# A change to a kernel

A Trainium2 kernel in raw Bass. Each change is traced through the code before it is run; then its result is given, and at the end why.

## The inputs

From the reference program:

~~~python
D_MODEL = 2048
BATCH = 1
SEQ = 256
DEPTH = 1
CHUNK = 64
N_MIXERS = 2
N_RWKV = (DEPTH + N_MIXERS - 1) // N_MIXERS
N_MAMBA = DEPTH // N_MIXERS
RWKV_HEAD = 64
RWKV_HEADS = D_MODEL // RWKV_HEAD
LORA_DECAY = 96
LORA_ICLR = 96
LORA_VALUE = 64
LORA_GATE = 256
GN_EPS = 64e-5
SSM_INNER = 2 * D_MODEL
SSM_HEAD = 64
SSM_HEADS = SSM_INNER // SSM_HEAD
SSM_GROUPS = 8
SSM_HPG = SSM_HEADS // SSM_GROUPS
SSM_STATE = 128
SSM_CONV = 4
SSM_BC = SSM_GROUPS * SSM_STATE
SSM_CONV_DIM = SSM_INNER + 2 * SSM_BC
SSM_PROJ = SSM_INNER + SSM_CONV_DIM + SSM_HEADS
FFN_HIDDEN = 5504
FFN_CONV = 3
RMS_EPS = 1e-6
N_MOD = 6
ATTN_WIDTH = D_MODEL // 2
HEAD_DIM = 64
N_Q_HEADS = ATTN_WIDTH // HEAD_DIM
N_KV_HEADS = 2
GROUP = N_Q_HEADS // N_KV_HEADS
KV_WIDTH = N_KV_HEADS * HEAD_DIM
WINDOW = 128
BLOCK = 128
RNN_WIDTH = D_MODEL - ATTN_WIDTH
RNN_HEAD_DIM = 128
N_RNN_HEADS = RNN_WIDTH // RNN_HEAD_DIM
MIX_WIDTH = ATTN_WIDTH + RNN_WIDTH
D_FF = 4 * D_MODEL
EPS = 1e-6
def setup_inputs(seed=0):
    out = dict(first_inputs(seed))
    for name, value in second_inputs(seed + 1).items():
        if name != "x":
            out[name + "_2"] = value
    return out
def setup_inputs(seed=0):
    import zlib
    import numpy as np
    out = dict(_drawn_inputs(seed))
    spreads = {}
    factors = {'rwkv_w1': 3.418,
     'rwkv_w2': 3.391,
     'rwkv_a0': 2.79,
     'rwkv_ln_b': 8.0,
     'ffn_conv_b': 8.0,
     'rnn_lb_logits_2': 8.0,
     'rnn_norm_gain_2': 2.827,
     'attn_sinks_2': 2.728,
     'attn_out_gain_2': 3.177}
    for name, (base, spread) in spreads.items():
        noise = np.random.default_rng([zlib.crc32(name.encode()), seed]).standard_normal(out[name].shape)
        drawn = base * np.exp(spread * noise) if base else spread * noise
        out[name] = jnp.asarray(drawn.astype(out[name].dtype))
    for name, factor in factors.items():
        out[name] = (out[name] * factor).astype(out[name].dtype)
    return out
~~~

## The kernel

This version passes the check below. Parts that the changes do not touch are left out, as marked.

~~~python
from contextlib import ExitStack
import numpy as np
import concourse.bass as bass
from concourse import mybir
ALU = mybir.AluOpType
ACT = mybir.ActivationFunctionType
AX = mybir.AxisListType.X
F32 = mybir.dt.float32
FR = mybir.dt.float32r
U32 = mybir.dt.uint32
P = 128
T = 256
D = 2048
ND = D // P
# ... lines 15 to 19 left out
NU = DFF // P
KAPPA = float(np.exp(-0.5))
# ... lines 22 to 27 stand in the diff
    ("norm_ffn_pre", 16), ("norm_ffn_post", 16), ("rwkv_mu", 96), ("rwkv_w0", 16), ("rwkv_a0", 16),
    ("rwkv_k_k", 16), ("rwkv_k_a", 16), ("rwkv_r_k", 16), ("rwkv_ln_w", 16), ("rwkv_ln_b", 16),
# ... lines 30 to 36 left out
    at, out = 0, {}
# ... lines 38 to 41 left out
VOFF, NVEC = offsets(VEC_FIELDS)
# ... lines 43 to 49 left out
        self.sem, self.n = sem, len(names)
# ... lines 51 to 61 left out
        self.groups, self.tile0 = groups, tile0
        self.first, self.end = groups[0][0]["number"], groups[-1][-1]["number"] + 1
# ... lines 64 to 68 left out
def two_blocks(nc, A):
    ctx = ExitStack()
    with ctx:
        def sem(name):
            return ctx.enter_context(nc.semaphore("s_" + name))
        def sb(stack, name, shape, dt=F32):
            return stack.enter_context(nc.sbuf_tensor(name, shape, dt))
        numbers = [0]
# ... lines 77 to 83 stand in the diff
                    for kc in range(8)]
        tiles_planned = [0]
# ... lines 86 to 106 left out
        def flat(gm):
            return [c for chunks in gm.groups for c in chunks]
        wr, wo_ = A["rwkv_w_rkv"], A["rwkv_w_o"][0]
        quads = [[(4 * g, 4)] for g in range(4)]
        g_r, g_k, g_v = (plan_gemm(wr[0, i], quads, list(range(ND))) for i in range(3))
# ... lines 112 to 132 left out
        g_p = plan_gemm(A["w_in_2"][0], segs, list(range(ND)))
        g_o2 = plan_gemm(A["w_out_2"][0], quads, list(range(ND)))
        g_m = []
        for q in range(4):
            segs = [[(i, 4)] for i in range(16 * q, 16 * q + 16, 4)]
            f1 = plan_gemm(A["w_up_2"][0], segs, list(range(ND)))
            g_m.append((f1, plan_gemm(A["w_down_2"][0], quads, list(range(16 * q, 16 * q + 16)))))
# ... lines 140 to 148 stand in the diff
        for n, c in enumerate(flat(g_o)):
            stream += [c]
        for n, c in enumerate([c for f1, f2 in g_f for c in flat(f1) + flat(f2)]):
            stream += [c] + ([rest.pop(0)] if rest and n % 6 == 5 else [])
        stream += flat(g_p)
        end_p = len(stream)
        stream += flat(g_o2)
        for f1, f2 in g_m:
            stream += flat(f1) + flat(f2)
        end_m = len(stream)
        place = {c["number"]: i for i, c in enumerate(stream) if c["kind"] == "w"}
# ... lines 160 to 166 stand in the diff
        s_first, s_x0, s_l1 = sem("first"), sem("x0"), sem("l1")
# ... lines 168 to 173 stand in the diff
        s_sq, s_sqmm, s_ms, s_rt, s_rc, s_bc, s_rst = (
            sem("sq"), sem("sqmm"), sem("ms"), sem("rt"), sem("rc"), sem("bc"), sem("rst"))
        s_nm, s_h, s_pad, s_sh, s_mix, s_lora, s_lo = (
            sem("nm"), sem("h"), sem("pad"), sem("sh"), sem("mix"), sem("lora"), sem("lo"))
        s_xh, s_xl = sem("xh"), sem("xl")
# ... lines 179 to 194 left out
        zV = Steps(sem("zV"), "mean var rec nrm add out".split())
# ... lines 196 to 207 left out
                   + [x for n in range(MASKED) for x in (f"L{n}_0", f"L{n}_1", f"e{n + 2}", f"q{n + 2}", f"k{n + 2}")]
                   + "q7 k7 og0 og1 og2 og3 rs rc fin0 fin1 fin2 fin3".split())
# ... lines 210 to 215 stand in the diff
                for ch in chunks:
                    if ch is chunks[-1]:
                        chunk_done[ch["number"]] = (s_tile, gm.base[g] + ch["width"] // P)
# ... lines 219 to 221 left out
        X = sb(ctx, "X", [P, ND, T])
        V = sb(ctx, "V", [P, NVEC])
        C = sb(ctx, "C", [P, NCST])
        MOD = sb(ctx, "MOD", [P, 96])
        BT = sb(ctx, "BT", [P, 96])
        SC = sb(ctx, "SC", [P, 16])
        GA = sb(ctx, "GA", [P, 16])
        GB = sb(ctx, "GB", [P, 16])
        OMKA = sb(ctx, "OMKA", [P, 16])
        STA = sb(ctx, "STA", [P, P])
        NV = sb(ctx, "NV", [P, 2])
        RST = sb(ctx, "RST", [P, T])
        MX = sb(ctx, "MX", [P, 4, T])
        XX = sb(ctx, "XX", [P, 3, T])
        R = sb(ctx, "R", [P, ND, T])
        pair_wt = ctx.enter_context(nc.psum_tensor("ps01", [P, 2, 512], F32))
        pair_q = ctx.enter_context(nc.psum_tensor("ps23", [P, 2, 512], F32))
        banks = [pair_wt[:, 0, :], pair_wt[:, 1, :], pair_q[:, 0, :], pair_q[:, 1, :]]
        pair_yu = ctx.enter_context(nc.psum_tensor("ps45", [P, 2, 512], F32))
        banks += [pair_yu[:, 0, :], pair_yu[:, 1, :]]
        banks += [ctx.enter_context(nc.psum_tensor(f"ps{i}", [P, 512], F32)) for i in range(6, 8)]
        RAW, ACC, WH, WL = {}, {}, {}, {}
# ... lines 244 to 251 left out
        HV = sb(st_a, "HV", [P, ND, T + 1])
        TH = sb(st_a, "TH", [96, T])
        AL = sb(st_a, "AL", [96, T])
        SG = sb(st_a, "SG", [P, 2, T])
# ... lines 256 to 266 stand in the diff
        st_r.close()
        st_raw.close()
        st_s = ExitStack()
# ... lines 270 to 317 left out
        sb(st_g, "clear_of_e", [P, 2576])
        weight_rings(st_g, "d")
# ... lines 320 to 325 stand in the diff
        VT = flat_r[:, 2560:2816].rearrange("p (n m) -> p n m", n=2)
        DIST = flat_r[:, 2816:3072]
        SM = flat_r[:, 3072:3200].rearrange("p (h n) -> p h n", h=16)
# ... lines 329 to 331 left out
        def vec(name, j=0, n=None):
            at, size = VOFF[name]
            return V[:, at + j:at + j + (size - j if n is None else n)]
# ... lines 335 to 337 left out
        ident, ones, blk = cst("ident"), cst("ones"), cst("blk")
# ... lines 339 to 348 left out
        def xa(k):
# ... lines 350 to 368 left out
        def barrier(e, tally, counted=True):
            if counted:
# ... lines 371 to 382 stand in the diff
        xx_done += [(s_sqmm, 2 * ND + j + 1) for j in range(ND)]
        mx_done += [(s_xn, ND + j // 2 * 2 + 2) for j in range(ND)]
        xx_done += [(s_sqmm, 3 * ND + j + 1) for j in range(ND)]
        xx_done += [(s_sqmm, 4 * ND + j + 1) for j in range(ND)]
        mx_done += [(s_h, ND + j + 1) for j in range(8)]
        xx_done += [(s_sqmm, 5 * ND + j + 1) for j in range(8)]
        mx_done += [(s_xn, 2 * ND + j // 2 * 2 + 2) for j in range(ND)]
        xx_done += [(s_sqmm, 5 * ND + 8 + j + 1) for j in range(ND)]
# ... lines 391 to 409 stand in the diff
        READER = {"z": (aA, "s1"), "a": (aA, "a1"), "n": (aV, "max"), "nb": (aV, "kkn"), "bt0": (aA, "bkt0"),
                  "bt1": (aA, "bkt1"), "g0": (aV, "gm0"), "g1": (aV, "gm1"), "g2": (aV, "gm2"), "g3": (aV, "gm3"),
# ... lines 412 to 479 left out
        b_banks = o_banks + [banks[7][:, :]]
        f_uses = []
        for (a, a_end), (f1, f2) in zip(thirds, g_f):
# ... lines 483 to 489 stand in the diff
        def acc_of(tag, piece):
            return ACC[tag][:, 0 if tag == "b" else piece % 2, :]
        slot_of, landed, seen = [], [], [0] * RAWN
# ... lines 493 to 498 left out
        def sync_program(sp):
            for tag, lo, hi, free in ring_of:
                if free:
                    sp.wait_ge(*free)
                for i in range(lo, hi):
# ... lines 504 to 510 stand in the diff
                        sp.dma_start(dst(RAW[tag], slot_of[i]), src).then_inc(s_raw[slot_of[i]], 16)
            for q in range(4):
                sp.wait_ge(s_xn, 3 * ND + 4 * q + 4)
                sp.dma_start(A["out"][:, 4 * q:4 * q + 4, :], X[:, 4 * q:4 * q + 4, :]).then_inc(s_out, 16)
            sp.wait_ge(s_out, 64)
        def tensor_program(pe):
            tally = Tally()
            at = [0]
            last7 = [None]
# ... lines 520 to 532 stand in the diff
                                           ones[:, 0:1], start=True, stop=True)
                        mm.then_inc(s_adamm, 1)
                        last7[0] = (s_mod, piece + 1)
            def walk(number):
                walk_to(place[number] + 1)
            def stat(stage, j, n):
                if j == 0:
                    take7()
                pe.wait_ge(s_sq, sq_at[stage] + j + 1)
                i = (xx_at[stage] + j) % 3
                for t in range(2):
                    mm = pe.matmul(banks[7][:, t:t + 1], XX[:, i, t * P:(t + 1) * P], ones[:, 0:1],
                                   start=(j == 0 and t == 0), stop=(j == n - 1), skip_group_check=True)
                mm.then_inc(s_sqmm, 1)
            def over_rows(stage):
                pe.wait_ge(s_rc, rms_no[stage] + 1)
                for t in range(2):
                    mm = pe.matmul(banks[7][:, t * P:(t + 1) * P], NV[:, t:t + 1].to_broadcast([P, P]), ident,
                                   start=True, stop=True)
                mm.then_inc(s_bc, 1)
                last7[0] = (s_rst, rms_no[stage] + 1)
            def rms(stage, n, first=0):
                for j in range(first, n):
                    stat(stage, j, n)
                over_rows(stage)
            def stat_behind(stage):
                def hook(g, ci, half):
# ... lines 560 to 562 left out
            def rows_in_second(stage):
                def hook(g, ci, half):
# ... lines 565 to 567 left out
            def gemm(gm, acts, ready, limit, stage=None, hook=None):
                for g, chunks in enumerate(gm.groups):
                    nt = n_tiles(gm, g)
                    for ci, ch in enumerate(chunks):
                        walk(min(ch["number"] + 2, limit - 1))
                        tag = tag_of(place[ch["number"]])
                        w, width = ch["number"] % WN, ch["width"]
                        pe.wait_ge(s_wl, ch["number"] + 1)
                        for kk_, k in enumerate(ch["ks"]):
                            if g == 0:
                                if stage:
                                    stat(stage, k, ND)
                                pe.wait_ge(*ready(k))
                            for t in range(nt):
                                i = gm.base[g] + t
                                if k == 0 and tile_before[i] is not None:
                                    pe.wait_ge(s_ev, tile_before[i] + 1)
                                o = kk_ * width + t * P
                                bank = banks[tile_bank[i]]
                                pe.matmul(bank[:, :], WH[tag][:, w, o:o + P], acts(k), start=(k == 0), stop=False)
                                last = k == chunks[-1]["ks"][-1]
                                mm = pe.matmul(bank[:, 0:T], WL[tag][:, w, o:o + P], acts(k)[:, 0:T],
                                               start=False, stop=last)
                                if last:
                                    mm.then_inc(s_tile, 1)
                            if hook and kk_ == 1 and len(ch["ks"]) == 4:
                                hook(g, ci, 0)
                        if ch is not chunks[-1]:
                            mm.then_inc(s_used, 1)
                        if hook:
                            hook(g, ci, 1)
# ... lines 599 to 614 left out
            def side(r):
                b = r + 1 if r < 7 else None
                e = r - 2 if r > 1 else None
                if b is not None:
# ... lines 619 to 621 left out
                    bank = take("a", b, "z")
# ... lines 623 to 626 left out
                    bank = take("a", b, "a")
# ... lines 628 to 644 left out
                    over_heads(take("a", b, "nb"), NS).then_inc(aP.sem, 1)
                yield
# ... lines 647 to 653 stand in the diff
                    mm.then_inc(s_adamm, 1)
# ... lines 655 to 659 left out
                if b is not None:
                    pe.wait_ge(*aV(b, "bk"))
                    for gg in range(2):
                        bank = take("a", b, f"bt{gg}")
# ... lines 664 to 668 left out
                    for gg in range(2):
                        bank = [take("a", b, f"g{2 * gg + h}") for h in range(2)]
# ... lines 671 to 678 left out
                if e is not None:
                    pe.wait_ge(s_lw1, 16 * e + 16)
                    bank = take("e", e, "g")
# ... lines 682 to 841 left out
            def hgrn():
# ... lines 843 to 882 left out
                for step in range(5):
                    if step < 4:
                        bank = o_banks[step % 3]
# ... lines 886 to 901 left out
            def beside_o2():
                behind = stat_behind("o2")
                def hook(g, ci, half):
# ... lines 905 to 912 left out
                    if g == 0 and ci == 3 and half:
                        pe.wait_ge(*gV(0, "fin3"))
                        last7[0] = gV(0, "fin3")
# ... lines 916 to 939 stand in the diff
                weave(stage_t(r) if r < 8 else None, stage_s(r - 1) if 0 < r < 9 else None, side(r))
            at[0] = end_s
            barrier(pe, tally)
# ... lines 943 to 947 left out
            for f1, f2 in g_f:
                gemm(f1, xb, lambda k: (s_xl, split_at["f"] + k + 1), lim)
                gemm(f2, fa, lambda k, done=done: (s_fl, done + k + 1), lim,
                     hook=stat_behind("f2") if f2 is g_f[-1][1] else None)
# ... lines 952 to 958 left out
            for f1, f2 in g_m:
                first, final = f1 is g_m[0][0], f2 is g_m[-1][1]
                gemm(f1, xd, lambda k: (s_xl, split_at["m"] + k + 1), lim, stage="m" if first else None,
                     hook=rows_in_second("m") if first else None)
                gemm(f2, fb, lambda k, done=done: (s_fl, done + k + 1), lim,
                     hook=stat_behind("m2") if final else None)
                done += 16
            rms("m2", ND, 12)
        def scalar_program(act):
            tally = Tally()
            at = [0]
            def walk(number):
                while at[0] <= place[number]:
                    i = at[0]
                    item = stream[i]
                    at[0] += 1
                    if item["kind"] == "w":
                        n, size, tag = item["number"], item["size"], tag_of(i)
                        act.wait_ge(*landed[i])
                        if n >= WN:
                            act.wait_ge(*chunk_done[n - WN])
                        act.activation(WH[tag][:, n % WN, 0:size], RAW[tag][:, slot_of[i], 0:size],
                                       ACT.Copy).then_inc(s_wh, 1)
# ... lines 982 to 995 left out
            def rms(stage, tiles, ready):
                for j, src in enumerate(tiles):
                    act.wait_ge(*ready(j))
                    square(stage, j, src)
                root(stage)
# ... lines 1001 to 1005 left out
            def squared_behind(stage, gm, n_pg):
                def hook(g, ci, ch):
# ... lines 1008 to 1021 left out
            def gemm(gm, limit, evac, hook=None, evac_first=()):
                for g, chunks in enumerate(gm.groups):
                    for ci, ch in enumerate(chunks):
                        walk(min(ch["number"] + 2, limit - 1))
                        last = ch is chunks[-1]
                        if last and g in evac_first:
                            evac(gm, g)
                        if hook:
                            hook(g, ci, ch)
                        if last and g not in evac_first:
                            evac(gm, g)
            def evac_to(dst):
                def evac(gm, g):
                    for t in range(n_tiles(gm, g)):
                        i = gm.base[g] + t
                        act.wait_ge(s_tile, i + 1)
                        act.activation(dst(gm, g, t), banks[tile_bank[i]][:, 0:T], ACT.Copy).then_inc(s_evh, 1)
                return evac
# ... lines 1040 to 1051 stand in the diff
                    for j in range(4 * ci, 4 * ci + 4):
                        xa_hi(which, j)
                return hook
            def prenorm(stage, dst, scale, bias):
                for j in range(ND):
                    i = (mx_at[stage] + j) % 4
                    act.wait_ge(s_nm, nm_at[stage] + j + 1)
# ... lines 1059 to 1061 left out
                    act.activation(dst(j)[:, 0:T], MX[:, i, :], ACT.Copy).then_inc(s_xh, 1)
# ... lines 1063 to 1294 left out
            act.dma_start(V[:, :], A["vecs"]).then_inc(s_first, 16)
            act.dma_start(C[:, :], A["csts"]).then_inc(s_first, 16)
            act.dma_start(X[:, :, :], A["x"]).then_inc(s_x0, 16)
# ... lines 1298 to 1318 stand in the diff
            gemm(g_v, g_v.end, evac_to(to_v))
            barrier(act, tally)
# ... lines 1321 to 1323 left out
            barrier(act, tally)
            lim = g_p.end
            for j in range(ND):
                act.activation(XB[:, j, 0:T], R[:, j, :], ACT.Copy).then_inc(s_xh, 1)
# ... lines 1328 to 1334 stand in the diff
            for f1, f2 in g_f:
                for g, chunks in enumerate(f1.groups):
# ... lines 1337 to 1340 left out
                    for t in range(2 * nt):
# ... lines 1342 to 1345 left out
                        act.activation(UT[:, u, 2:T + 2], banks[tile_bank[i]][:, 0:T], ACT.Copy).then_inc(s_evh, 1)
                    if n_val:
                        act.wait_ge(s_fl, n_val)
                    for t in range(2 * nt):
# ... lines 1350 to 1352 left out
                        act.activation(CVR[:, u, :], UT[:, u, 2:T + 2], ACT.Identity,
                                       scale=V[:, cwo + 172 + tile:cwo + 172 + tile + 1],
# ... lines 1355 to 1384 left out
            for f1, f2 in g_m:
                for g, chunks in enumerate(f1.groups):
# ... lines 1387 to 1398 left out
                    for t in range(4):
                        act.wait_ge(s_y0, n_um + t + 1)
                        act.activation(FB[:, 4 * g + t, 0:T], UM[:, (n_um + t) % 4, :], ACT.Copy).then_inc(s_fh, 1)
# ... lines 1402 to 1406 left out
        def vector_program(dve):
            tally = Tally()
            at = [0]
            unread = []
            def ada_finish():
# ... lines 1412 to 1419 stand in the diff
                j = 2 * kc + k
# ... lines 1421 to 1427 stand in the diff
                    if piece > 1:
                        dve.wait_ge(s_adamm, piece if tag == "b" else piece - 1)
                    dve.tensor_scalar(acc, src, SC[:, j:j + 1], None, ALU.mult).then_inc(s_ada, 1)
            def walk_to(end):
                while at[0] < end:
                    i = at[0]
                    item, slot, tag = stream[i], slot_of[i], tag_of(i)
                    at[0] += 1
                    if i % 2:
                        ada_finish()
                    if item["kind"] == "w":
                        n, size = item["number"], item["size"]
                        dve.wait_ge(s_wh, n + 1)
                        dve.tensor_tensor(WL[tag][:, n % WN, 0:size], RAW[tag][:, slot, 0:size],
# ... lines 1442 to 1448 stand in the diff
            def walk(number):
                walk_to(place[number] + 1)
            def root_mean(stage, n):
                ada_finish()
                dve.wait_ge(s_sqmm, sq_at[stage] + n_sq[stage])
                dve.tensor_scalar(NV[:, :], banks[7][:, 0:2], 1.0 / n, 1e-6, ALU.mult, ALU.add).then_inc(s_ms, 1)
            def root_inverse(stage):
                dve.wait_ge(s_rt, rms_no[stage] + 1)
                dve.reciprocal(NV[:, :], NV[:, :]).then_inc(s_rc, 1)
# ... lines 1458 to 1460 left out
            def rms(stage, n):
                root(stage, n)
                dve.wait_ge(s_rst, rms_no[stage] + 1)
# ... lines 1464 to 1468 left out
            def gemm(gm, limit, evac, hook=None, evac_first=()):
                for g, chunks in enumerate(gm.groups):
                    for ci, ch in enumerate(chunks):
                        last = ch is chunks[-1]
                        if last and g in evac_first:
                            evac(gm, g)
                        walk(min(ch["number"] + 2, limit - 1))
                        if hook:
                            hook(g, ci)
                        if last and g not in evac_first:
                            evac(gm, g)
            def evac_to(dst):
                def evac(gm, g):
                    for t in range(n_tiles(gm, g)):
                        i, d = gm.base[g] + t, dst(gm, g, t)
                        dve.wait_ge(s_evh, tally.up("evh"))
                        dve.tensor_tensor(d, banks[tile_bank[i]][:, T:2 * T], d, ALU.add).then_inc(s_ev, 1)
                return evac
            def accumulate(gm, g):
                for t in range(n_tiles(gm, g)):
                    i, d = gm.base[g] + t, to_r(gm, g, t)
                    dve.wait_ge(s_tile, i + 1)
# ... lines 1491 to 1510 stand in the diff
                        if j < 4 * ci + 4:
                            xa_mix(which, j)
# ... lines 1513 to 1515 left out
            def residual(stage, lo=None, first=None):
                rms(stage, D)
                for jj in range(8 + (2 if lo else 1)):
                    u = mx_at[stage] + 2 * jj
                    if jj < 8:
                        dve.wait_ge(*mx_done[u - 3])
                        dve.wait_ge(s_rs, xn_at[stage] + 2 * jj + 2)
                        dve.tensor_tensor(MX[:, u % 4:u % 4 + 2, :], R[:, 2 * jj:2 * jj + 2, :],
                                          RST[:, None, :].to_broadcast([P, 2, T]), ALU.mult).then_inc(s_pm, 1)
# ... lines 1525 to 1883 left out
            def normed(j):
                u = mx_at["at"] + j
                dve.wait_ge(*mx_done[u - 4])
                dve.tensor_tensor(MX[:, u % 4, :], PJ[:, j, :], RST[:, :], ALU.mult).then_inc(s_nm, 1)
            n_sq = {"x": 16, "o": 16, "f": 16, "f2": 16, "p": 16, "at": 8, "o2": 16, "m": 16, "m2": 16}
            dve.wait_ge(s_first, 32)
            dve.tensor_tensor(BT[:, :], vec("ada_b"), vec("ada_table"), ALU.add).then_inc(s_bt, 1)
# ... lines 1891 to 1921 stand in the diff
            ada_finish()
            barrier(dve, tally)
# ... lines 1924 to 1929 left out
            barrier(dve, tally)
            lim = g_p.end
            split_all("o", xb)
            dve.wait_ge(s_mod, 6)
            gates(vec("norm_mix_post"), MOD[:, 32:48])
            gemm(g_o, lim, evac_to(to_r))
# ... lines 1936 to 1942 stand in the diff
            for f1, f2 in g_f:
                for g, chunks in enumerate(f1.groups):
# ... lines 1945 to 1948 left out
                    for t in range(2 * nt):
                        i, u = f1.base[g] + t, (n_ut + t) % 4
                        dve.wait_ge(s_evh, tally.up("evh"))
                        dve.tensor_tensor(UT[:, u, 2:T + 2], banks[tile_bank[i]][:, T:2 * T], UT[:, u, 2:T + 2],
                                          ALU.add).then_inc(s_ev, 1)
# ... lines 1954 to 2024 left out
        def gpsimd_program(pool):
            tally = Tally()
            def shifted(stage, j):
                u = xx_at[stage] + j
                pool.wait_ge(s_h, j + 1)
                if u >= 3:
                    pool.wait_ge(*xx_done[u - 3])
                pool.tensor_tensor(XX[:, u % 3, :], HV[:, j, 0:T], HV[:, j, 1:T + 1],
                                   ALU.subtract).then_inc(s_sh, 1)
# ... lines 2034 to 2040 left out
            def side(r):
                b = r + 1 if r < 7 else None
                e = r - 2 if r > 1 else None
                if b is not None:
# ... lines 2045 to 2051 left out
                    pool.tensor_tensor(b2(kp), K[:, j0:j0 + 2, :], b2(kp), ALU.mult).then_inc(aG.sem, 1)
# ... lines 2053 to 2058 left out
                    pool.wait_ge(*aG(b, "zu0"))
                    pool.memset(UV[0:64, :, 1, :], 0.0).then_inc(aG.sem, 1)
# ... lines 2061 to 2074 stand in the diff
            barrier(pool, tally)
            pool.dma_start(M64, A["m64"][:, 0:T]).then_inc(s_m64, 16)
# ... lines 2077 to 2080 left out
            barrier(pool, tally)
            pool.memset(UT[:, :, 0:2], 0.0).then_inc(s_utz, 1)
            pool.wait_ge(s_xn, 2 * ND)
            pool.dma_start(DIST, A["dist"]).then_inc(s_di, 16)
            pool.dma_start(MK, A["hmask"]).then_inc(s_mk, 16)
# ... lines 2086 to 2104 left out
        at, n = COFF[name]
# ... lines 2106 to 2154 left out
    A = {n: nc.dram_tensor(f"in_{n}", a.shape, mybir.dt.from_np(a.dtype), kind="ExternalInput").ap()
         for n, a in arrays.items()}
# ... lines 2157 to 2161 left out
~~~

## The check

Each version is built for the chip and then run in the instruction-level simulator with its race detector on. The run must end, and the outputs must be finite and agree with the reference within bounds. A version can fail by a data race, a semaphore race, a deadlock, NaN or inf, wrong values, a read of memory that it has not written, or a refusal by the build. The simulator fills memory that was never written with NaN and refuses most reads of bytes that still belong to an earlier tile.

## Change 1, to the kernel above

~~~diff
--- before.py
+++ after.py
@@ -22,6 +22,9 @@
 RAWN = 4
 DEPTH = {"a": 4, "s": 2, "b": 4, "d": 4}
 WN = 3
+ADA_BLOCK = (0, 2, 1, 3) + tuple(range(4, 12))
+ADA_BANK = (0, 1, 4) + (7,) * 9
+EARLY = 32
 MASKED = 5
 VEC_FIELDS = [
     ("c", 16), ("ada_b", 96), ("ada_table", 96), ("norm_mix_pre", 16), ("norm_mix_post", 16),
@@ -77,7 +80,8 @@
         pieces = [0]
         def plan_ada(piece):
             def cols(kc):
-                return A["ada_w"][kc * 256:(kc + 1) * 256, piece * 1024:(piece + 1) * 1024].rearrange(
+                col = ADA_BLOCK[piece] * 1024
+                return A["ada_w"][kc * 256:(kc + 1) * 256, col:col + 1024].rearrange(
                     "(j p) n -> p j n", p=P)
             return [{"kind": "ada", "piece": piece, "kc": kc, "number": 8 * piece + kc,
                      "parts": [(lambda R_, s: R_[:, s, :].rearrange("p (j n) -> p j n", j=2), cols(kc))]}
@@ -140,9 +144,11 @@
         stream = []
         for piece in range(4):
             stream += plan_ada(piece)
+        stream[30:30] = flat(g_r)[1:2]
+        stream[28:28] = flat(g_r)[0:1]
         rest = [x for piece in range(4, 12) for x in plan_ada(piece)]
         for n, c in enumerate(flat(g_r) + flat(g_k) + flat(g_v)):
-            stream += [c] + ([rest.pop(0)] if n % 16 in (3, 5, 7, 9, 11) or n == 45 else [])
+            stream += [c] * (n > 1) + ([rest.pop(0)] if n % 16 in (3, 5, 7, 9, 11) or n == 45 else [])
         end_r = len(stream)
         stream += [rest.pop(0) for _ in range(32)]
         end_s = len(stream)
@@ -160,7 +166,7 @@
         tile_bank, tile_before, in_bank = [], [], {}
         for gm in [g_r, g_k, g_v, g_o] + [x for p in g_f for x in p] + [g_p, g_o2] + [x for p in g_m for x in p]:
             for i in range(gm.tile0, gm.tile_end):
-                b = (i - gm.tile0) % 6 if gm is g_p else i % 7
+                b = (i - gm.tile0) % {g_p: 6, g_r: 5}.get(gm, 7)
                 tile_bank.append(b)
                 tile_before.append(in_bank.get(b))
                 in_bank[b] = i
@@ -168,6 +174,7 @@
         s_raw = [sem(f"raw{i}") for i in range(RAWN)]
         s_wh, s_wl, s_used, s_tile = sem("wh"), sem("wl"), sem("used"), sem("tile")
         s_evh, s_acc, s_ev = sem("evh"), sem("acc"), sem("ev")
+        s_adp = sem("adp")
         s_ada, s_adamm, s_mod = sem("ada"), sem("adamm"), sem("mod")
         s_bar = sem("bar")
         s_sc, s_bt, s_ga, s_gb = sem("sc"), sem("bt"), sem("ga"), sem("gb")
@@ -210,6 +217,10 @@
         hP = Steps(sem("hP"), "sc tr av".split())
         hA = Steps(sem("hA"), "ex pr pt".split())
         hV = Steps(sem("hV"), "ss mx nm dn rc".split())
+        def ada_half_no(number, k):
+            return number + 1 if number < EARLY else EARLY + 2 * (number - EARLY) + k + 1
+        def ada_done(number):
+            return ada_half_no(number, 1)
         chunk_done, n_used = {}, 0
         for gm in [g_r, g_k, g_v, g_o] + [x for p in g_f for x in p] + [g_p, g_o2] + [x for p in g_m for x in p]:
             for g, chunks in enumerate(gm.groups):
@@ -256,11 +267,6 @@
         K = sb(st_a, "K", [P, ND, T])
         st_raw = ExitStack()
         raw_ring(st_raw, "a")
-        st_l = ExitStack()
-        LW1 = sb(st_l, "LW1", [P, ND, 96])
-        LA1 = sb(st_l, "LA1", [P, ND, 96])
-        LG1 = sb(st_l, "LG1", [P, ND, 256])
-        st_l.close()
         st_r = ExitStack()
         XA = sb(st_r, "XA", [P, ND, 2 * T], FR)
         weight_rings(st_r, "a")
@@ -320,6 +326,9 @@
         raw_ring(st_g, "d")
         st_g.close()
         flat_r = R[:, :, :].rearrange("p k t -> p (k t)")
+        LW1 = flat_r[:, 1024:2560].rearrange("p (j n) -> p j n", j=ND)
+        LA1 = flat_r[:, 2560:4096].rearrange("p (j n) -> p j n", j=ND)
+        LG1 = K[:, :, :]
         KD = R[:, 0:4, :].rearrange("p (g h) t -> p g h t", g=2)
         SS = flat_r[:, 1024:1792].rearrange("p (s n) -> p s n", s=2)
         PT = flat_r[:, 1792:2560].rearrange("p (s n) -> p s n", s=2)
@@ -371,12 +380,18 @@
                 e.drain().then_inc(s_bar, 1)
             e.wait_ge(s_bar, 4 * tally.up("bar"))
         mx_done, xx_done = [], []
-        mx_done += [(s_h, j + 1) for j in range(ND)]
+        mx_place = {}
         xx_done += [(s_sqmm, j + 1) for j in range(ND)]
-        mx_done += [(s_lora, i + 1) for i in range(3 * ND)]
-        xx_done += [(s_mix, 3 * j + 3) for j in range(ND)]
-        mx_done += [(s_xl, i + 1) for i in range(3 * ND)]
-        xx_done += [(s_mix, 3 * ND + i + 1) for i in range(3 * ND)]
+        for j in range(-2, ND):
+            if j + 2 < ND:
+                mx_place["x", j + 2] = len(mx_done)
+                mx_done.append((s_h, j + 3))
+            if j >= 0:
+                mx_place["r", j] = len(mx_done)
+                mx_done.append((s_xl, j + 1))
+        xx_done += [(s_mix, 4 * j + 4) for j in range(ND)]
+        mx_done += [(s_xl, ND + i + 1) for i in range(2 * ND)]
+        xx_done += [(s_mix, 4 * ND + i + 1) for i in range(2 * ND)]
         mx_done += [(s_xn, j // 2 * 2 + 2) for j in range(ND)]
         xx_done += [(s_sqmm, ND + j + 1) for j in range(ND)]
         mx_done += [(s_xl, 4 * ND + j + 1) for j in range(ND)]
@@ -391,19 +406,23 @@
         xx_done += [(s_sqmm, 6 * ND + 8 + j + 1) for j in range(ND)]
         mx_done += [(s_xn, 3 * ND + j // 2 * 2 + 2) for j in range(ND)]
         xx_done += [(s_sqmm, 7 * ND + 8 + j + 1) for j in range(ND)]
-        mx_at = {"x": 0, "lora": 16, "r": 64, "k": 80, "v": 96, "o": 112, "f": 128, "f2": 144,
-                 "at": 160, "o2": 168, "m2": 184}
-        xx_at = {"x": 0, "lora": 16, "r": 32, "k": 48, "v": 64, "o": 80, "f": 96, "f2": 112, "p": 128,
-                 "at": 144, "o2": 152, "m": 168, "m2": 184}
+        mx_at = {"k": 32, "v": 48, "o": 64, "f": 80, "f2": 96, "at": 112, "o2": 120, "m2": 136}
+        xx_at = {"x": 0, "r": 16, "k": 32, "v": 48, "o": 64, "f": 80, "f2": 96, "p": 112, "at": 128, "o2": 136,
+                 "m": 152, "m2": 168}
         sq_at = {"x": 0, "o": 16, "f": 32, "f2": 48, "p": 64, "at": 80, "o2": 88, "m": 104, "m2": 120}
         rms_no = {"x": 0, "o": 1, "f": 2, "f2": 3, "p": 4, "at": 5, "o2": 6, "m": 7, "m2": 8}
         split_at = {"r": 0, "k": 16, "v": 32, "o": 48, "f": 64, "p": 80, "o2": 96, "m": 112}
-        mix_at = {"lora": 0, "r": 48, "k": 64, "v": 80}
-        shift_at = {"lora": 0, "r": 16, "k": 32, "v": 48}
+        shift_at = {"r": 0, "k": 16, "v": 32}
         nm_at = {"x": 0, "f": 16, "at": 32}
         xn_at = {"o": 0, "f2": 16, "o2": 32, "m2": 48}
         pm_at = {"o": 0, "f2": 8, "o2": 16, "m2": 24}
         cols_of = {"r": 0, "k": 1, "v": 2}
+        def mx_no(stage, j):
+            return mx_place[stage, j] if (stage, j) in mx_place else mx_at[stage] + j
+        def mix_no(which, j):
+            return 4 * j + 4 if which == "r" else {"k": 64, "v": 80}[which] + j + 1
+        WINDOW = [18, 20, 22, 24, 26, 28, 31, 34]
+        LORA_BEHIND = {(0, 1): (8,), (1, 0): (9,), (1, 1): (10,), (2, 0): (11, 12), (2, 1): (13, 14), (3, 0): (15,)}
         ROUND = [("a", "z"), ("a", "a"), ("e", "m1"), ("a", "n"), ("e", "v"), ("a", "nb"), ("p", "w"), ("e", "vb"), ("a", "bt0"),
                  ("a", "bt1"), ("a", "g0"), ("a", "g1"), ("a", "g2"), ("a", "g3"), ("e", "g"), ("a", "bb"),
                  ("a", "bv")]
@@ -483,7 +502,7 @@
             for g, chunks in enumerate(f1.groups):
                 i0 = a + 2 * g
                 f_uses.append((i0, min(2, a_end - i0)))
-        ring_of = [("a", 0, end_r, None), ("s", end_r, end_s, (s_bar, 8)), ("b", end_s, end_p, (s_bar, 12)),
+        ring_of = [("a", 0, end_r, None), ("s", end_r, end_s, (s_bar, 4)), ("b", end_s, end_p, (s_bar, 8)),
                    ("d", end_p, end_m, (s_tile, g_p.tile_end))]
         def tag_of(i):
             return next(tag for tag, lo, hi, _ in ring_of if lo <= i < hi)
@@ -504,7 +523,9 @@
                     if i >= lo + DEPTH[tag]:
                         old = stream[i - DEPTH[tag]]
                         if old["kind"] == "ada":
-                            sp.wait_ge(s_ada, 2 * old["number"] + 2)
+                            sp.wait_ge(s_ada, ada_done(old["number"]))
+                            if old["number"] < EARLY:
+                                sp.wait_ge(s_adp, old["number"] + 1)
                         else:
                             sp.wait_ge(s_wl, old["number"] + 1)
                     for dst, src in stream[i]["parts"]:
@@ -520,13 +541,44 @@
             def take7():
                 if last7[0] is not None:
                     pe.wait_ge(*last7[0])
+            def early_half(i):
+                item, acc = stream[i], acc_of("a", stream[i]["piece"])
+                piece, kc = item["piece"], item["kc"]
+                bank = banks[ADA_BANK[piece]]
+                if piece == 3 and kc == 0:
+                    take7()
+                pe.wait_ge(*landed[i])
+                for m in range(8):
+                    mm = pe.matmul(bank[:, m:m + 1], RAW["a"][:, slot_of[i], 1024 + m * P:1024 + (m + 1) * P],
+                                   SC[:, 2 * kc + 1:2 * kc + 2], start=(kc == 0 and m == 0), stop=False,
+                                   skip_group_check=True)
+                mm.then_inc(s_adp, 1)
+                if kc == 7:
+                    pe.wait_ge(s_ada, ada_done(item["number"]))
+                    for m in range(8):
+                        mm = pe.matmul(bank[:, m:m + 1], acc[:, m * P:(m + 1) * P], ones[:, 0:1], start=False,
+                                       stop=True, skip_group_check=True)
+                    mm.then_inc(s_adamm, 1)
+                    if piece == 3:
+                        last7[0] = (s_mod, 4)
+            def low_rank(j):
+                for which, lw, outs in ((0, LW1, [(5, 0, 0, 96)]), (1, LA1, [(5, T, 0, 96)]),
+                                        (2, LG1, [(6, 0, 0, P), (6, T, P, P)])):
+                    n = 3 * j + which
+                    pe.wait_ge(s_mix, 4 * j + which + 1)
+                    for b, z, o, m in outs:
+                        mm = pe.matmul(banks[b][0:m, z:z + T], lw[:, j, o:o + m], R[:, n % 4, :],
+                                       start=(j == 0 and z == 0), stop=(j == ND - 1), skip_group_check=True)
+                    mm.then_inc(s_lora, 1)
             def walk_to(end):
                 while at[0] < end:
                     item, tag = stream[at[0]], tag_of(at[0])
                     at[0] += 1
-                    if item["kind"] == "ada" and item["kc"] == 7:
+                    if item["kind"] == "ada" and item["number"] < EARLY:
+                        early_half(at[0] - 1)
+                    elif item["kind"] == "ada" and item["kc"] == 7:
                         piece = item["piece"]
-                        pe.wait_ge(s_ada, 16 * piece + 16)
+                        pe.wait_ge(s_ada, ada_done(item["number"]))
                         take7()
                         for m in range(8):
                             mm = pe.matmul(banks[7][:, m:m + 1], acc_of(tag, piece)[:, m * P:(m + 1) * P],
@@ -647,7 +699,7 @@
                 if r in (2, 4, 6, 8):
                     piece = 5 + r // 2
                     bank = take("p", r, "w")
-                    pe.wait_ge(s_ada, 16 * piece + 16)
+                    pe.wait_ge(s_ada, ada_done(8 * piece + 7))
                     for m in range(8):
                         mm = pe.matmul(bank[:, m:m + 1], ACC["s"][:, piece % 2, m * P:(m + 1) * P], ones[:, 0:1],
                                        start=True, stop=True)
@@ -916,24 +968,29 @@
                     behind(g, ci, half)
                 return hook
             pe.wait_ge(s_first, 32)
-            rms("x", ND)
-            walk_to(32)
+            pe.wait_ge(s_sc, 1)
+            walk_to(3)
+            for j in range(ND):
+                stat("x", j, ND)
+                if j % 2:
+                    walk_to(4 + j // 2)
+            walk_to(12)
+            over_rows("x")
+            walk_to(16)
             pe.wait_ge(s_l1, 48)
-            for j in range(ND):
-                for which, lw, outs in ((0, LW1, [(0, 0, 96)]), (1, LA1, [(1, 0, 96)]),
-                                        (2, LG1, [(2, 0, P), (3, P, P)])):
-                    n = 3 * j + which
-                    pe.wait_ge(s_mix, n + 1)
-                    i = (mx_at["lora"] + n) % 4
-                    for b, o, m in outs:
-                        mm = pe.matmul(banks[b][0:m, 0:T], lw[:, j, o:o + m], MX[:, i, :], start=(j == 0),
-                                       stop=(j == ND - 1))
-                    mm.then_inc(s_lora, 1)
-            barrier(pe, tally)
-            walk(0)
-            walk(2)
+            for j in range(8):
+                walk_to(WINDOW[j])
+                low_rank(j)
+            pe.wait_ge(s_mod, 3)
+            def beside_r(g, ci, half):
+                if g == 0:
+                    for j in LORA_BEHIND.get((ci, half), ()):
+                        low_rank(j)
             for gm, which in ((g_r, "r"), (g_k, "k"), (g_v, "v")):
-                gemm(gm, xa, lambda k, which=which: (s_xl, split_at[which] + k + 1), g_v.end)
+                if gm is g_k:
+                    pe.wait_ge(s_lo, 1)
+                gemm(gm, xa, lambda k, which=which: (s_xl, split_at[which] + k + 1), g_v.end,
+                     hook=beside_r if gm is g_r else None)
             barrier(pe, tally)
             weave(side(-1))
             for r in range(10):
@@ -1040,12 +1097,16 @@
             def no_evac(gm, g):
                 pass
             def xa_hi(which, j):
-                n = mix_at[which] + j
-                u = mx_at[which] + j
-                act.wait_ge(s_mix, n + 1)
-                act.activation(XA[:, j, 0:T], MX[:, u % 4, :], ACT.Copy).then_inc(s_xh, 1)
+                act.wait_ge(s_mix, mix_no(which, j))
+                act.activation(XA[:, j, 0:T], MX[:, mx_no(which, j) % 4, :], ACT.Copy).then_inc(s_xh, 1)
             def mix_hook(which):
                 def hook(g, ci, ch):
+                    if which == "k" and g == 1 and ci == 0:
+                        act.wait_ge(s_lora, 3 * ND)
+                        act.activation(TH[:, :], banks[5][0:96, 0:T], ACT.Tanh)
+                        act.activation(SG[:, 0, :], banks[6][:, 0:T], ACT.Sigmoid)
+                        act.activation(SG[:, 1, :], banks[6][:, T:2 * T], ACT.Sigmoid)
+                        act.activation(AL[:, :], banks[5][0:96, T:2 * T], ACT.Copy).then_inc(s_lo, 1)
                     if g < 3:
                         return
                     act.wait_ge(*chunk_done[ch["number"]])
@@ -1298,21 +1359,26 @@
             act.wait_ge(s_first, 32)
             act.activation(SC[:, :], vec("c"), ACT.Silu).then_inc(s_sc, 1)
             rms("x", [X[:, j, :] for j in range(ND)], lambda j: (s_x0, 16))
-            act.wait_ge(s_gb, 1)
-            for j in range(ND):
+            def h_tile(j):
+                act.wait_ge(s_gb, 1 + j // 8)
                 act.wait_ge(s_nm, nm_at["x"] + j + 1)
-                act.activation(HV[:, j, 1:T + 1], MX[:, (mx_at["x"] + j) % 4, :], ACT.Identity, scale=GA[:, j:j + 1],
+                act.activation(HV[:, j, 1:T + 1], MX[:, mx_no("x", j) % 4, :], ACT.Identity, scale=GA[:, j:j + 1],
                                bias=MOD[:, j:j + 1]).then_inc(s_h, 1)
-            act.wait_ge(s_lora, 48)
-            act.activation(TH[:, :], banks[0][0:96, 0:T], ACT.Tanh)
-            act.activation(SG[:, 0, :], banks[2][:, 0:T], ACT.Sigmoid)
-            act.activation(SG[:, 1, :], banks[3][:, 0:T], ACT.Sigmoid)
-            act.activation(AL[:, :], banks[1][0:96, 0:T], ACT.Copy)
-            barrier(act, tally)
-            walk(0)
-            for j in range(ND):
-                if j in (5, 10):
-                    walk(j // 5)
+            h_tile(0)
+            h_tile(1)
+            for j in range(6):
+                h_tile(j + 2)
+                xa_hi("r", j)
+            for j in (6, 7):
+                walk(j - 6)
+                xa_hi("r", j)
+            h_tile(8)
+            h_tile(9)
+            for j in range(8, ND):
+                if j in (10, 13):
+                    walk(2 + j // 13)
+                if j < ND - 2:
+                    h_tile(j + 2)
                 xa_hi("r", j)
             gemm(g_r, g_v.end, evac_to(to_r), mix_hook("k"), evac_first=(3,))
             gemm(g_k, g_v.end, evac_to(to_k), mix_hook("v"), evac_first=(3,))
@@ -1328,7 +1394,7 @@
             gemm(g_o, lim, evac_to(to_r), squared_behind("o", g_o, 1))
             residual("o", g_o, 1)
             rms("f", [X[:, j, :] for j in range(ND)], lambda j: (s_xn, xn_at["o"] + j // 2 * 2 + 2))
-            act.wait_ge(s_gb, 2)
+            act.wait_ge(s_gb, 3)
             prenorm("f", xb, lambda j: GA[:, j:j + 1], lambda j: MOD[:, 48 + j:48 + j + 1])
             n_ut, n_val, group, f2_end = 0, 0, 0, None
             act.wait_ge(s_utz, 1)
@@ -1412,8 +1478,9 @@
                 while unread:
                     piece = unread.pop(0)
                     dve.wait_ge(s_adamm, piece + 1)
-                    dve.tensor_tensor(MOD[:, 8 * piece:8 * piece + 8], banks[7][:, 0:8],
-                                      BT[:, 8 * piece:8 * piece + 8], ALU.add).then_inc(s_mod, 1)
+                    o = 8 * ADA_BLOCK[piece]
+                    dve.tensor_tensor(MOD[:, o:o + 8], banks[ADA_BANK[piece]][:, 0:8], BT[:, o:o + 8],
+                                      ALU.add).then_inc(s_mod, 1)
             def ada_half(i, k):
                 tag, piece, kc = tag_of(i), stream[i]["piece"], stream[i]["kc"]
                 acc = acc_of(tag, piece)
@@ -1421,7 +1488,7 @@
                 src = RAW[tag][:, slot_of[i], k * 1024:(k + 1) * 1024]
                 dve.wait_ge(*landed[i])
                 if j:
-                    dve.wait_ge(s_ada, 16 * piece + j)
+                    dve.wait_ge(s_ada, ada_half_no(stream[i]["number"], k) - 1)
                     dve.scalar_tensor_tensor(out=acc, in0=src, scalar=SC[:, j:j + 1], in1=acc, op0=ALU.mult,
                                              op1=ALU.add).then_inc(s_ada, 1)
                 else:
@@ -1442,7 +1509,7 @@
                                           WH[tag][:, n % WN, 0:size].bitcast(F32), ALU.subtract).then_inc(s_wl, 1)
                     else:
                         piece, kc = item["piece"], item["kc"]
-                        for k in range(2):
+                        for k in range(1 if item["number"] < EARLY else 2):
                             ada_half(i, k)
                         if kc == 7:
                             unread.append(piece)
@@ -1491,20 +1558,44 @@
                     dve.tensor_tensor(d, banks[tile_bank[i]][:, 0:T], d, ALU.add).then_inc(s_acc, 1)
                     dve.wait_ge(s_acc, tally.up("acc"))
                     dve.tensor_tensor(d, banks[tile_bank[i]][:, T:2 * T], d, ALU.add).then_inc(s_ev, 1)
-            def mixed(stage, n, j, which, xu):
-                u = mx_at[stage] + n
+            def mixed(dst, j, which, xu):
                 col = VOFF["rwkv_mu"][0] + 16 * which + j
-                if u >= 4:
-                    dve.wait_ge(*mx_done[u - 4])
-                dve.scalar_tensor_tensor(out=MX[:, u % 4, :], in0=XX[:, xu % 3, :], scalar=V[:, col:col + 1],
+                dve.scalar_tensor_tensor(out=dst, in0=XX[:, xu % 3, :], scalar=V[:, col:col + 1],
                                          in1=HV[:, j, 1:T + 1], op0=ALU.mult, op1=ALU.add).then_inc(s_mix, 1)
             def xa_mix(which, j):
                 dve.wait_ge(s_sh, shift_at[which] + j + 1)
-                mixed(which, j, j, cols_of[which], xx_at[which] + j)
+                u = mx_no(which, j)
+                dve.wait_ge(*mx_done[u - 4])
+                mixed(MX[:, u % 4, :], j, cols_of[which], xx_at[which] + j)
             def xa_lo(which, j):
                 dve.wait_ge(s_xh, split_at[which] + j + 1)
-                dve.tensor_tensor(XA[:, j, T:2 * T], MX[:, (mx_at[which] + j) % 4, :],
+                dve.tensor_tensor(XA[:, j, T:2 * T], MX[:, mx_no(which, j) % 4, :],
                                   XA[:, j, 0:T].bitcast(F32), ALU.subtract).then_inc(s_xl, 1)
+            def x_normed(j):
+                u = mx_no("x", j)
+                if u >= 4:
+                    dve.wait_ge(*mx_done[u - 4])
+                dve.tensor_tensor(MX[:, u % 4, :], X[:, j, :], RST[:, :], ALU.mult).then_inc(s_nm, 1)
+            def first_mixes(j):
+                if j + 2 < ND:
+                    x_normed(j + 2)
+                dve.wait_ge(s_sh, shift_at["r"] + j + 1)
+                for i in range(3):
+                    n = 3 * j + i
+                    if n == 0:
+                        dve.wait_ge(s_l1, 48)
+                    if n > 3:
+                        dve.wait_ge(s_lora, n - 3)
+                    mixed(R[:, n % 4, :], j, 3 + i, xx_at["r"] + j)
+                xa_mix("r", j)
+                if j:
+                    xa_lo("r", j - 1)
+            def first_gain(half):
+                z = slice(8 * half, 8 * half + 8)
+                dve.wait_ge(s_mod, 2 * half + 2)
+                dve.tensor_scalar(GA[:, z], MOD[:, 16 + 8 * half:24 + 8 * half], 1.0, None, ALU.add).then_inc(s_ga, 1)
+                dve.wait_ge(s_ga, half + 1)
+                dve.tensor_tensor(GA[:, z], GA[:, z], vec("norm_mix_pre", 8 * half, 8), ALU.mult).then_inc(s_gb, 1)
             def mix_hook(which):
                 def hook(g, ci):
                     for j in range(4 * ci, 4 * ci + 5) if g == 3 else []:
@@ -1891,31 +1982,26 @@
             dve.tensor_scalar(OMKA[:, :], vec("rwkv_k_a"), -1.0, 1.0, ALU.mult, ALU.add)
             dve.wait_ge(s_bt, 1)
             dve.wait_ge(s_sc, 1)
-            rms("x", D)
-            walk_to(32)
+            walk_to(12)
+            root_mean("x", D)
+            walk_to(13)
+            root_inverse("x")
+            walk_to(17)
             ada_finish()
-            dve.wait_ge(s_mod, 4)
-            dve.tensor_scalar(GA[:, :], MOD[:, 16:32], 1.0, None, ALU.add).then_inc(s_ga, 1)
-            dve.wait_ge(s_ga, 1)
-            dve.tensor_tensor(GA[:, :], GA[:, :], vec("norm_mix_pre"), ALU.mult).then_inc(s_gb, 1)
-            for j in range(ND):
-                u = mx_at["x"] + j
-                if u >= 4:
-                    dve.wait_ge(*mx_done[u - 4])
-                dve.tensor_tensor(MX[:, u % 4, :], X[:, j, :], RST[:, :], ALU.mult).then_inc(s_nm, 1)
-            for j in range(ND):
-                dve.wait_ge(s_sh, j + 1)
-                for i in range(3):
-                    mixed("lora", 3 * j + i, j, 3 + i, xx_at["lora"] + j)
-            barrier(dve, tally)
-            walk(0)
-            for j in range(ND + 1):
-                if j in (5, 10):
-                    walk(j // 5)
-                if j < ND:
-                    xa_mix("r", j)
-                if j:
-                    xa_lo("r", j - 1)
+            first_gain(0)
+            dve.wait_ge(s_rst, rms_no["x"] + 1)
+            x_normed(0)
+            x_normed(1)
+            for j in range(8):
+                walk_to(WINDOW[j])
+                first_mixes(j)
+            ada_finish()
+            first_gain(1)
+            for j in range(8, ND):
+                if j in (10, 13):
+                    walk(2 + j // 13)
+                first_mixes(j)
+            xa_lo("r", ND - 1)
             gemm(g_r, g_v.end, evac_to(to_r), mix_hook("k"), evac_first=(3,))
             gemm(g_k, g_v.end, evac_to(to_k), mix_hook("v"), evac_first=(3,))
             gemm(g_v, g_v.end, evac_to(to_v))
@@ -1936,7 +2022,7 @@
             residual("o")
             dve.wait_ge(s_mod, 10)
             dve.tensor_scalar(GA[:, :], MOD[:, 64:80], 1.0, None, ALU.add).then_inc(s_ga, 1)
-            dve.wait_ge(s_ga, 2)
+            dve.wait_ge(s_ga, 3)
             dve.tensor_tensor(GA[:, :], GA[:, :], vec("norm_ffn_pre"), ALU.mult).then_inc(s_gb, 1)
             prenorm("f", xb)
             n_ut, n_val, group = 0, 0, 0
@@ -2061,14 +2147,11 @@
                 if e is not None and e < 7:
                     pool.wait_ge(*zP(e, "g"))
                     load_g(e + 1)
-            pool.dma_start(LW1[:, :, :], A["rwkv_w1"][0].rearrange("(j p) n -> p j n", p=P)).then_inc(s_l1, 16)
-            pool.dma_start(LA1[:, :, :], A["rwkv_a1"][0].rearrange("(j p) n -> p j n", p=P)).then_inc(s_l1, 16)
-            pool.dma_start(LG1[:, :, :], A["rwkv_g1"][0].rearrange("(j p) n -> p j n", p=P)).then_inc(s_l1, 16)
+            pool.dma_start(LW1, A["rwkv_w1"][0].rearrange("(j p) n -> p j n", p=P)).then_inc(s_l1, 16)
+            pool.dma_start(LA1, A["rwkv_a1"][0].rearrange("(j p) n -> p j n", p=P)).then_inc(s_l1, 16)
+            pool.dma_start(LG1, A["rwkv_g1"][0].rearrange("(j p) n -> p j n", p=P)).then_inc(s_l1, 16)
             pool.memset(HV[:, :, 0:1], 0.0).then_inc(s_pad, 1)
             pool.wait_ge(s_pad, 1)
-            for j in range(ND):
-                shifted("lora", j)
-            barrier(pool, tally)
             for stage in ("r", "k", "v"):
                 for j in range(ND):
                     shifted(stage, j)
~~~

### Trace

1. The diff, hunk by hunk.
   - Constants: `ADA_BLOCK` permutes pieces 1 and 2, `ADA_BANK` gives pieces 0 to 3 banks 0, 1, 4, 7, and `EARLY` is 32.
   - `plan_ada` takes its columns by block.
   - Stream: chunks 0 and 1 of `g_r` move in among the first 32 ada items.
   - `tile_bank`: `g_r` uses 5 banks.
   - New semaphore `s_adp`; new counting functions `ada_half_no` and `ada_done` for `s_ada`.
   - `LW1`, `LA1` and `LG1` move from their own stack into R tiles 4 to 9, R tiles 10 to 15, and K.
   - `mx_done`/`xx_done`: the x and r uses of the four-slot MX ring are interleaved and the lora uses leave it. New `mx_place`, `mx_no`, `mix_no`, `WINDOW`, `LORA_BEHIND`.
   - `ring_of`: barrier thresholds drop by 4. Sync also waits on `s_adp`.
   - Tensor: `early_half`, `low_rank`, `beside_r`, a new opening, and a wait on `s_lo`.
   - Scalar: `h_tile`, a new `xa_hi`, and the low-rank activations in `mix_hook`.
   - Vector: `mixed`, `xa_mix`, `x_normed`, `first_mixes`, `first_gain`.
   - GpSimd: the lora shifts and one barrier go.

2. Stream. Inserting at 30 and then at 28 gives ada 0–27 at indices 0–27, chunk 0 at 28, ada 28–29 at 29–30, chunk 1 at 31, and ada 30–31 at 32–33. `[c] * (n > 1)` drops the two moved chunks later on. `WINDOW` ends at 34, which covers all of these.

3. `s_ada` counts. An early item increments once, so item n leaves n+1. The DVE waits `ada_half_no(...) - 1` = n before its next step. Item 32 half 0 waits 32 and leaves 33; half 1 leaves 34. `ada_done(32)` is 34, so the counts agree. The early DVE half uses SC columns 0, 2, …, 14 and the PE half uses `2 * kc + 1`, so together they cover all 16.

4. Early PSUM groups. For piece 0, `start=(kc == 0 and m == 0)` clears the bits of bank 0. The Trainium skill's PSUM page says `first_mm` clears the whole 2 KiB bank over the quadrants written and that later writes overwrite where the bit is clear. Columns 1 to 7 therefore overwrite first and accumulate afterwards. Does piece 3 collide with the x statistics in bank 7? `if piece == 3 and kc == 0: take7()` waits on `(s_rst, 1)`, set by `over_rows("x")`, which is issued before `walk_to(16)`; item 24 comes later. Banks 0, 1 and 4 are released to `g_r` by `pe.wait_ge(s_mod, 3)`.

5. Low-rank storage. `LW1` needs 16·96 = 1536 values, 1024 to 2560; `LA1` ends at 4096, exactly R's length. The mixes use R tiles 0–3, so there is no overlap with the weights. Does the evacuation of `g_r` group 0 into R overwrite a live mix? `low_rank(15)` is issued at chunk 3, half 0, before the last matmuls that raise `s_tile`. The skill's TensorE page states that matmuls complete in program order, so `act.wait_ge(s_tile, i + 1)` closes that.

6. Low-rank banks. In bank 5, columns 0:T start at j=0 and columns T:2T start without the flag on bits just cleared over the same three quadrants. Bank 6 does the same with 128 rows. `g_r` stays in banks 0 to 4, and `g_k` waits for `s_lo`.

7. Building the MX ring table by hand. j=-2 appends x0 at 0. j=-1 appends x1 at 1. j=0 appends x2 at 2, then r0 at 3. j=1 appends x3 at 4 and r1 at 5. A middle trip, j=7, gives x9 at 16 and r7 at 17. At the end x15 is 28, r13 29, r14 30, r15 31. That is 32 entries, matching `"k": 32`. Continuing: k, v to 64, o to 80, f to 96, f2 to 112, at to 120, o2 to 136, m2 to 152, all matching `mx_at`. The last entry is `(s_xn, 3 * ND + 15 // 2 * 2 + 2)` = (s_xn, 64).

8. Waits of the ring's writers. `x_normed(j)` guards with `if u >= 4`; u=0, 1, 2 skip, and u=4 waits entry 0, `(s_h, 1)`. The old `mixed` had the same guard. The new `xa_mix` reads:
   `u = mx_no(which, j)` then `dve.wait_ge(*mx_done[u - 4])`, with no guard. Does every caller give u of at least 4? The k stage starts at 32 and r1 is 5, which waits entry 1, `(s_h, 2)`. But `first_mixes(0)` calls `xa_mix("r", 0)` with u = 3, so the index is -1. Python takes the last element of the list. By the time the vector program is emitted the list is complete, so the emitted wait is `s_xn >= 64`.

9. Can `s_xn` reach 64 without the DVE passing this point? Sync waits `s_xn` up to `3 * ND + 16` = 64 before its last output DMA, and the count's printed uses (`xn_at` o 0, f2 16, o2 32, m2 48) place its last 16 increments in the closing m2 residual. The residual's DVE half, `dve.tensor_tensor(MX[:, u % 4:u % 4 + 2, :], R[...], ...)`, comes after the wait in DVE program order. The remaining lines that raise `s_xn` are left out, but the final residual needs `s_wl`, `s_pm` and `s_rst` chains that start from DVE instructions behind this one.

10. Following the stall. The DVE has issued `x_normed(0)` to `x_normed(2)` and mixes n=0, 1, 2, so `s_mix` stands at 3. The ACT runs `h_tile(2)` and then `xa_hi("r", 0)` waits `mix_no` = 4, which never arrives. The PE passes `low_rank(0)`, whose waits are 1, 2, 3; ada items 18 and 19 (kc 2 and 3) do not need the stopped DVE, so it stops at `low_rank(1)`, which needs `s_mix` 5. GpSimd meanwhile fills its XX slots and waits on `(s_mix, 4)`. Sync runs out of raw slots because `s_ada` stays at 18. Nothing else feeds the DVE.

11. Places before the stall. `first_gain(0)` waits `s_mod` 2, met after `walk_to(17)` and `ada_finish`. `h_tile` waits `s_gb` at `1 + j // 8`, met. `s_l1` reaches 48 from three DMAs of 16. SC is ordered by `s_sc` on the PE. Raw slots are freed only after both `s_ada` and `s_adp`. No earlier fault shows.

12. Weighing. The accumulation groups, counts and aliases hold in the printed lines. The one fault is the index -1 in `xa_mix` for r0, which makes the DVE wait near the start for a value reached only at the kernel's end. It is met on every schedule, so a deadlock is the forecast.

Verdict before the run: it deadlocks (chance of passing: 3 in 100).

### Result

The version deadlocked.

~~~text
DeadlockException: Deadlock detected!
simulate(): machine quiescent with 42 timeline(s) still parked — deadlock:
  core 0 I-10381: parked on SemWait { wait: SyncWait { sync_type: semaphore, id: 131, ant_name: Some("s_h"), wait_mode: sem_ge_imm, wait_value: Some(4), wait_reg: None }, receive_overhead_ns: 8 }
  core 0 I-10915: parked on SemWait { wait: SyncWait { sync_type: semaphore, id: 134, ant_name: Some("s_mix"), wait_mode: sem_ge_imm, wait_value: Some(5), wait_reg: None }, receive_overhead_ns: 29 }
  core 0 I-111: parked on SemWait { wait: SyncWait { sync_type: semaphore, id: 115, ant_name: Some("s_ada"), wait_mode: sem_ge_imm, wait_value: Some(19), wait_reg: None }, receive_overhead_ns: 0 }
[cut]
~~~

## Trying a fix

Step 8 of the trace found this: index -1 for r0 makes the DVE wait `s_xn` 64. The printed parks fit step 10: `s_h` 4 needs x3's norm, `s_mix` 5 needs r0, and `s_ada` 19 needs the next ada step, all behind that wait. The message is cut before the DVE's own line.

~~~diff
--- before.py
+++ after.py
@@ -1566,5 +1566,6 @@
                 dve.wait_ge(s_sh, shift_at[which] + j + 1)
                 u = mx_no(which, j)
-                dve.wait_ge(*mx_done[u - 4])
+                if u >= 4:
+                    dve.wait_ge(*mx_done[u - 4])
                 mixed(MX[:, u % 4, :], j, cols_of[which], xx_at[which] + j)
             def xa_lo(which, j):
~~~

r0 is the first use of MX slot 3, so it owes no wait; r1 has place 5 and keeps `(s_h, 2)`. The other printed `u - 4` sites are guarded or start at 112. Behind the stall, `s_lora` n - 3, the `s_xl` waits and the walks at 10 and 13 form no cycle in the printed lines. The remaining risk is a hidden race or a count in left-out lines, such as later uses of `s_ga` and `s_gb`. Chance of passing: 87 in 100.

The patched version passed the check.

The pass confirms that the index -1 was the fault and that no second fault stops the check; the patched version was not run on a chip. The guard cures it: it drops only a wait that slot 3's first use does not owe, and gives up no overlap and no part of the change. The forecast's doubt about later uses of `s_ga` and `s_gb` was needless: those uses stand in the diff.

## Why change 1 failed

The deciding rule comes from the code: a wait must not need an increment that only later instructions of the waiting engine enable. Before the change, `mixed` carried the guard `if u >= 4:` for every use of the ring that it wrote. A chip would hang too; the Trainium skill's page on debugging hangs lists unsatisfiable semaphore waits as a cause.

The trace in hindsight. The forecast was right, and step 8 decided it.

Step 3 is false in "Item 32 half 0 waits 32 and leaves 33": there j = 2·0 + 0 = 0, so the `if j:` branch with its `s_ada` wait is skipped; it does leave 33.

Step 10 is false in "GpSimd meanwhile fills its XX slots and waits on `(s_mix, 4)`": `shifted` waits `s_h` first, so at j=3 it parks on `s_h` 4. The printed park on `s_h` 4 therefore does not fit step 10, though the try says that the parks do; it still stands behind the DVE's wait.

Step 9 rested partly on left-out lines for what raises `s_xn`; the deadlock and the passing repair support it. The patched version keeps the early sums, low-rank aliases and banks of steps 3 to 6, so the check found no fault there.

To carry over. When a change renumbers the uses of a buffer ring, check for every first-lap use that the look-back index cannot be negative: in Python it silently picks an entry counted from the end of the list, and an early wait can then need the end of the kernel.
